# A change to a kernel

A Trainium2 kernel in raw Bass. Each change is traced through the code before it is run; then its result is given, and at the end why.

## The inputs

From the reference program:

~~~python
D_MODEL = 1024
BATCH = 1
SEQ = 2048
DEPTH = 1
DEC_BATCH = 1
DEC_SEQ = 64
PAST_LEN = 128
CHUNK = 64
MIX_WIDTH = D_MODEL
ATTN_WIDTH = MIX_WIDTH // 2
POOL_WIDTH = MIX_WIDTH - ATTN_WIDTH
HEAD_DIM = 64
N_HEADS = ATTN_WIDTH // HEAD_DIM
POOL_WINDOWS = (2, 4, 8, 16)
N_POOL_GROUPS = len(POOL_WINDOWS)
POOL_GROUP = POOL_WIDTH // N_POOL_GROUPS
POOL_HIST = max(POOL_WINDOWS) - 1
Q_BLOCK = 128
EPS = 1e-6
IN_COLS = 4 * ATTN_WIDTH + N_HEADS + 2 * POOL_WIDTH
kernel_name = "fox_pool_hybrid_stream_step"
_drawn_inputs = setup_inputs
def setup_inputs(seed: int = 0) -> dict:
    key = jax.random.key(seed)
    ks = jax.random.split(key, 20)
    f32 = jnp.float32
    D = D_MODEL
    nrm = lambda k, s: jax.random.normal(k, s, f32)
    return {
        "x_prompt": nrm(ks[0], (BATCH, SEQ, D)),
        "x_sample": nrm(ks[1], (DEC_BATCH, DEC_SEQ, D)),
        "c_prompt": nrm(ks[2], (BATCH, D)),
        "c_sample": nrm(ks[3], (DEC_BATCH, D)),
        "cache_k": nrm(ks[4], (DEPTH, DEC_BATCH, PAST_LEN, N_HEADS, HEAD_DIM)),
        "cache_v": nrm(ks[5], (DEPTH, DEC_BATCH, PAST_LEN, N_HEADS, HEAD_DIM)),
        "cache_logf": jax.nn.log_sigmoid(nrm(ks[6], (DEPTH, DEC_BATCH, PAST_LEN, N_HEADS)) + 2.0),
        "state_pool": nrm(ks[7], (DEPTH, DEC_BATCH, POOL_HIST, POOL_WIDTH)),
        "norm_g": 1.0 + 0.05 * nrm(ks[8], (DEPTH, D)),
        "w_ada": 0.3 * D ** -0.5 * nrm(ks[9], (DEPTH, D, 3 * D)),
        "b_ada": 0.02 * nrm(ks[10], (DEPTH, 3 * D)),
        "w_in": D ** -0.5 * nrm(ks[11], (DEPTH, D, IN_COLS)),
        "b_f": 0.1 * nrm(ks[12], (DEPTH, N_HEADS)),
        "w_pool": POOL_GROUP ** -0.5 * nrm(ks[13], (DEPTH, N_POOL_GROUPS, POOL_GROUP, POOL_GROUP)),
        "pool_scale": 1.0 + 0.1 * nrm(ks[14], (DEPTH, POOL_WIDTH)),
        "w_out": MIX_WIDTH ** -0.5 * nrm(ks[15], (DEPTH, MIX_WIDTH, D)),
        "final_g": 1.0 + 0.05 * nrm(ks[16], (D,)),
    }
def setup_inputs(seed=0):
    import zlib
    import numpy as np
    out = dict(_drawn_inputs(seed))
    spreads = {}
    factors = {'cache_k': 8.0, 'cache_v': 8.0, 'cache_logf': 8.0, 'state_pool': 8.0, 'pool_scale': 7.873}
    for name, (base, spread) in spreads.items():
        noise = np.random.default_rng([zlib.crc32(name.encode()), seed]).standard_normal(out[name].shape)
        drawn = base * np.exp(spread * noise) if base else spread * noise
        out[name] = __import__('jax').numpy.asarray(drawn.astype(out[name].dtype))
    for name, factor in factors.items():
        out[name] = (out[name] * factor).astype(out[name].dtype)
    return out
~~~

## The kernel

This version passes the check below. Parts that the changes do not touch are left out, as marked.

~~~python
from contextlib import ExitStack
import concourse.bass as bass
from concourse import mybir
F32 = mybir.dt.float32
F32R = mybir.dt.float32r
BF16 = mybir.dt.bfloat16
ALU = mybir.AluOpType
ACT = mybir.ActivationFunctionType
AX = mybir.AxisListType.X
P = 128
D = 1024
KT = D // P
SEQ = 2048
DEC = 64
PAST = 128
MASK_COLS = DEC + 4 * P
HEADS = 8
DH = 64
# ... lines 19 to 23 left out
T = SEQ + DEC
TC = T + PAST
NQ = SEQ // P
# ... lines 27 to 45 left out
def raw(x):
    return x.bitcast(F32)
class Tile:
    def __init__(self, n, kind, g):
        self.n, self.kind, self.g = n, kind, g
        base = {"K": COL_K, "Q": COL_Q, "U": COL_U, "PG": COL_PG, "AG": COL_AG}[kind]
        self.col = base + g * P
        self.split = kind in ("K", "Q")
# ... lines 54 to 59 left out
        self.j, self.slot, self.turn = j, j % slots, j // slots
# ... lines 61 to 126 left out
ROW_USES = {key: Use(j, ROW_RING) for key, j in ROW_EV.items()}
# ... lines 128 to 132 left out
def load_qk(sp, dram, bufs, h, landed, which=range(QK_PARTS)):
    pair, e = divmod(h, 2)
    lo, hi, top = e * DH, (e + 1) * DH, DH + 4
# ... lines 136 to 142 left out
    for n in which:
        dst, src = parts[n]
        sp.dma_start(raw(dst), src).then_inc(landed, 16)
def stage_project(nc, io, keep, dram):
# ... lines 147 to 151 left out
    with Scope(nc, "prj") as s:
# ... lines 153 to 178 left out
        with Scope(nc, "til") as b:
            wraw = b.sb("wraw", [P, KT, P])
            whi, wlo = [None] * 2, [None] * 2
# ... lines 182 to 197 left out
        (rows_in, const, turned, cols_ok, silu_ok, m_full, m_row, m_col, ab, g_in, gb_in,
         g_full, g_ok, g_out, small_in, w_hi, w_lo, sq, var, rs, nr, xn_ok, xturn, hf_ok,
         hi_ok, lo_ok, v_full, vf_ok, vhi_ok, vlo_ok, cv_in) = (s.sem(n) for n in names)
# ... lines 201 to 214 left out
        cols, ident = keep["cols"], keep["ident"]
# ... lines 216 to 279 left out
        def m_wait(eng, sem, key, ahead):
            eng.wait_ge(sem, M_USES[key].j + ahead)
        def store_v(sp, t):
# ... lines 283 to 286 left out
            sp.dma_start(dram["v"][t, 0:n, :], raw(vs[0:n, b, :, :]).rearrange("p h c -> p (h c)")).then_inc(vs_out[b], 16)
# ... lines 288 to 293 left out
        def store_chunk(sp, ch):
            t, cs = ch.tile, slice(ch.c0, ch.c0 + ch.n)
            if t.split:
                use = HL_USES[ch.i]
                name = "k" if t.kind == "K" else "q"
                sp.wait_ge(free_d, SPLIT_CHUNKS.index(ch.i) + 1)
                sp.dma_start(dram[name][t.g, 0, :, cs], raw(ohi[use.slot][:, 0:ch.n])).then_inc(hl_out[use.slot], 16)
                sp.dma_start(dram[name][t.g, 1, :, cs], raw(olo[use.slot][:, 0:ch.n])).then_inc(hl_out[use.slot], 16)
            elif t.kind == "AG":
                use = F_USES[ch.i]
                sp.wait_ge(free_a, PLAIN_CHUNKS.index(ch.i) + 1)
                sp.dma_start(dram["ag"][t.g, :, cs], of[use.slot][:, 0:ch.n]).then_inc(of_out[use.slot], 16)
        @block.sync
        def _(sp):
# ... lines 308 to 329 left out
            sp.dma_start(dram["v"][NT, :, :], raw(vs[:, b, :, :]).rearrange("p h c -> p (h c)")).then_inc(vs_out[b], 16)
            for t in range(NT):
                if t == GATE_AT:
                    for n in range(4):
                        sp.wait_ge(g_ok, n + 1)
                        sp.dma_start(dram["gate"][:, n * 256:(n + 1) * 256], grow[n]).then_inc(g_out, 16)
# ... lines 336 to 341 left out
            for kind, x in PROJECT_EVENTS:
                if kind == "weights":
                    load_weights(sp, x)
                elif kind == "chunk":
                    if x.i >= 1:
                        store_chunk(sp, TILE_CHUNKS[x.i - 1])
                    if x.i == FETCH_AT:
# ... lines 349 to 351 left out
                        for n in range(2):
                            sp.wait_ge(hl_out[n], 32 * max(HL_USES[k].turn + 1 for k in FIRST_PAIR if HL_USES[k].slot == n))
                    if FETCH_AT <= x.i < FETCH_AT + QK_PARTS:
                        load_qk(sp, dram, keep["qk"], 0, keep["qk0_in"], (x.i - FETCH_AT,))
                elif kind == "state":
                    use = HL_USES["cache"]
                    m_wait(sp, m_free, ("cache", 0), 1)
                    for part, src in enumerate((ohi, olo)):
                        sp.dma_start(dram["k"][:, part, :, T:TC].rearrange("g p c -> p g c"),
                                     raw(src[use.slot][:, :]).rearrange("p (g c) -> p g c", g=PAIRS)).then_inc(hl_out[use.slot], 16)
# ... lines 362 to 387 left out
                elif kind == "z":
# ... lines 389 to 391 left out
                    for part, src in enumerate((ohi, olo)):
                        sp.dma_start(dram["z"][part, PAIRS + g, :, p0:p0 + w], raw(src[use.slot][:, 0:w])).then_inc(hl_out[use.slot], 16)
# ... lines 394 to 401 left out
            for n in range(2):
                sp.wait_ge(hl_out[n], 32 * sum(1 for v in HL_USES.values() if v.slot == n))
                sp.wait_ge(row_out[n], 16 * sum(row_dmas(k) for k, v in ROW_USES.items() if v.slot == n))
        @block.gpsimd
        def _(pool):
# ... lines 407 to 417 left out
            for t in range(NT):
                n = rows_of(t)
                pool.wait_ge(hi_ok, t + 1)
                pool.tensor_tensor(hlo[:, :, t * P:t * P + n], hf[:, t % 2, :].rearrange("p (k c) -> p k c", k=KT)[:, :, 0:n],
                                   raw(hhi[:, :, t * P:t * P + n]), ALU.subtract).then_inc(lo_ok, 1)
# ... lines 423 to 428 left out
            for t in TILES:
                pool.wait_ge(wt_hi, t.n + 1)
                pool.tensor_tensor(wlo[t.n % 2][:, :, :], wraw[:, :, :], raw(whi[t.n % 2][:, :, :]),
                                   ALU.subtract).then_inc(wt_lo, 1)
        @block.tensor
        def _(pe):
            def turn(t):
# ... lines 436 to 446 left out
            def gate():
# ... lines 448 to 455 left out
            def value(t):
                n = rows_of(t)
                pe.wait_ge(hi_ok, t + 1)
# ... lines 459 to 461 left out
                for h, w, split in ((hhi, vhi_w, w_hi), (hhi, vlo_w, w_lo), (hlo, vhi_w, w_lo)):
                    if h is hlo:
                        pe.wait_ge(lo_ok, t + 1)
                    for k in range(KT):
                        if t == 0:
                            pe.wait_ge(split, k + 1 if h is hhi else KT)
# ... lines 468 to 494 left out
            for kind, x in PROJECT_EVENTS:
                key = (kind, x.i if kind in ("chunk", "k_rows") else x)
                if key in M_USES and M_USES[key].j >= M_RING:
                    pe.wait_ge(m_free, M_USES[key].j - M_RING + 1)
                bank = mps[M_USES[key].slot] if key in M_USES else None
                if kind == "chunk":
# ... lines 501 to 504 left out
                    if before in SPLIT_CHUNKS:
                        pe.wait_ge(free_d, SPLIT_CHUNKS.index(before) + 1)
                    elif before >= 0:
                        pe.wait_ge(free_a, PLAIN_CHUNKS.index(before) + 1)
# ... lines 509 to 541 left out
                elif kind == "k_rows":
                    pe.wait_ge(kf_ok, K_CHUNKS.index(x.i) + 1)
# ... lines 544 to 561 left out
        def _(act):
# ... lines 563 to 587 left out
            def high(t):
# ... lines 589 to 592 left out
                act.activation(hhi[:, :, t * P:t * P + n], hf[:, t % 2, :].rearrange("p (k c) -> p k c", k=KT)[:, :, 0:n],
                               ACT.Copy).then_inc(hi_ok, 1)
# ... lines 595 to 610 left out
            def weights(n):
# ... lines 612 to 614 left out
                act.activation(whi[n % 2][:, :, :], wraw[:, :, :], ACT.Copy).then_inc(wt_hi, 1)
# ... lines 616 to 618 left out
            act.activation(sc[:, :], cols[:, ROW_CP:ROW_CP + 2 * KT], ACT.Silu).then_inc(silu_ok, 1)
# ... lines 620 to 651 left out
            for kind, x in PROJECT_EVENTS:
                if kind == "weights":
                    weights(x)
                elif kind == "chunk":
# ... lines 656 to 682 left out
                    if t.split:
                        use = HL_USES[x.i]
                        if use.turn:
                            act.wait_ge(hl_out[use.slot], 32 * use.turn)
                        act.activation(ohi[use.slot][:, 0:x.n], src, ACT.Copy, scale=SCALE if t.kind == "Q" else 1.0).then_inc(split_hi, 1)
                elif kind == "cache":
                    use = HL_USES["cache"]
                    m_wait(act, m_done, ("cache", 0), 1)
                    if use.turn:
                        act.wait_ge(hl_out[use.slot], 32 * use.turn)
# ... lines 693 to 699 left out
                elif kind == "z":
                    use, w = HL_USES[x], PARTS[x[1]][1]
                    m_wait(act, m_free, ("mix", x), 1)
                    act.wait_ge(hl_out[use.slot], 32 * use.turn)
                    act.activation(ohi[use.slot][:, 0:w], row[ROW_USES["z", x].slot][:, 0:w], ACT.Copy).then_inc(z_hi, 1)
        @block.vector
        def _(dve):
            def stats(t):
# ... lines 708 to 710 left out
                dve.tensor_scalar(r[1], r[0], 1.0 / D, EPS, ALU.mult, ALU.add).then_inc(var, 1)
# ... lines 712 to 714 left out
                dve.tensor_scalar(r[4], r[3], r[3], r[1], ALU.mult, ALU.mult).then_inc(nr, 1)
                dve.wait_ge(nr, 3 * t + 1)
                dve.tensor_scalar(r[5], r[4], -0.5, 1.5, ALU.mult, ALU.add).then_inc(nr, 1)
                dve.wait_ge(nr, 3 * t + 2)
                dve.tensor_scalar(r[5], r[5], r[3], None, ALU.mult).then_inc(nr, 1)
            def modulate(t):
# ... lines 721 to 726 left out
                for k in range(KT):
                    dve.tensor_scalar(hf[:, t % 2, k * P:k * P + n], src[:, k * P:k * P + n],
                                      keep["scale"][:, k, which:which + 1], keep["shift"][:, k, which:which + 1],
                                      ALU.mult, ALU.add).then_inc(hf_ok, 1)
# ... lines 731 to 741 left out
            def pool_part(g, p):
# ... lines 743 to 749 left out
                dve.wait_ge(free_a, PLAIN_CHUNKS.index(NCH * tile_of["U", g] + chunk) + 1)
# ... lines 751 to 774 left out
                dve.tensor_tensor(dlo[i % D_RING][:, 0:w], d, raw(dhi[i % D_RING][:, 0:w]), ALU.subtract).then_inc(d_ok, 1)
# ... lines 776 to 779 left out
            dve.tensor_copy(cols[:, :], ada[0][:, 0:NROWS]).then_inc(cols_ok, 1)
            dve.wait_ge(cols_ok, 1)
            dve.tensor_scalar(one_b[:, :], cols[:, ROW_B + KT:ROW_B + 2 * KT], 1.0, None, ALU.add).then_inc(ab, 1)
# ... lines 783 to 790 left out
            for n, (dst, bias) in enumerate(((keep["scale"], one_b[:, :]), (keep["shift"], cols[:, ROW_B:ROW_B + KT]))):
                for q in range(2):
                    ks = slice(4 * q, 4 * q + 4)
                    dve.tensor_tensor(dst[:, ks, :], ada[2 - 2 * n + q][:, 0:KT].rearrange("p (k w) -> p k w", w=2),
                                      bias[:, ks].unsqueeze(2).broadcast_to([P, 4, 2]), ALU.add).then_inc(ab, 1)
            dve.wait_ge(ab, 5)
            dve.tensor_tensor(keep["scale"][:, :, :], keep["scale"][:, :, :],
                              cols[:, ROW_G:ROW_G + KT].unsqueeze(2).broadcast_to(wide), ALU.mult).then_inc(ab, 1)
            dve.wait_ge(ab, 6)
            modulate(0)
            for k in range(KT):
                dve.wait_ge(w_hi, k + 1)
                dve.tensor_tensor(vlo_w[:, k, :], vraw[:, k, :], raw(vhi_w[:, k, :]), ALU.subtract).then_inc(w_lo, 1)
# ... lines 804 to 807 left out
            for t in range(NT):
                if t == GATE_AT:
                    dve.wait_ge(g_full, 1)
                    dve.wait_ge(gb_in, 64)
                    for n in range(4):
                        dve.tensor_tensor(grow[n], xps[GATE_SLOT][QUAD[n], n * 256:(n + 1) * 256], gate_b[n], ALU.add).then_inc(g_ok, 1)
# ... lines 814 to 833 left out
            step(dve.tensor_scalar(q, e, 2.0, None, ALU.add))
            step(dve.reciprocal(ax, q))
            step(dve.tensor_tensor(e, e, ax, ALU.mult))
            step(dve.tensor_tensor(sq_, e, e, ALU.mult))
            step(dve.tensor_scalar(q, sq_, 1.0 / 17, None, ALU.mult))
            for c in ODD:
                step(dve.scalar_tensor_tensor(out=q, in0=q, scalar=c, in1=sq_, op0=ALU.add, op1=ALU.mult))
            step(dve.scalar_tensor_tensor(out=q, in0=q, scalar=1.0, in1=e, op0=ALU.add, op1=ALU.mult))
            step(dve.scalar_tensor_tensor(out=lf[:, 0:NT, :], in0=q.rearrange("p (h t) -> p t h", t=NT), scalar=-2.0,
                                          in1=mn.rearrange("p (h t) -> p t h", t=NT), op0=ALU.mult, op1=ALU.add))
            for h in range(HEADS):
                last = dve.tensor_tensor_scan(cum[:, 1:NQ, h], one[:, 0:NQ - 1], lf[:, 0:NQ - 1, h], 0.0, ALU.mult, ALU.add)
            last.then_inc(f_ok, 1)
            for kind, x in PROJECT_EVENTS:
                if kind == "chunk" and x.tile.split:
                    use = HL_USES[x.i]
                    dve.wait_ge(split_hi, SPLIT_CHUNKS.index(x.i) + 1)
                    dve.scalar_tensor_tensor(out=olo[use.slot][:, 0:x.n], in0=acc[x.i % ACC_RING][:, 0:x.n],
                                             scalar=SCALE if x.tile.kind == "Q" else 1.0, in1=raw(ohi[use.slot][:, 0:x.n]),
                                             op0=ALU.mult, op1=ALU.subtract).then_inc(free_d, 1)
                elif kind == "cache":
                    use = HL_USES["cache"]
                    dve.wait_ge(z_hi, 1)
                    dve.tensor_tensor(olo[use.slot][:, :], mps[M_USES["cache", 0].slot][:, :], raw(ohi[use.slot][:, :]),
                                      ALU.subtract).then_inc(m_free, 1)
# ... lines 859 to 865 left out
                elif kind == "f_turn":
                    bank = mps[M_USES["f_turn", 0].slot]
                    dve.wait_ge(f_hi, 2)
                    for n, ps in ((0, slice(0, P)), (1, slice(0, 2 * HEADS))):
                        src, hi = bank[ps, n * P:(n + 1) * P], raw(fhi[ps, n, :])
                        dve.tensor_scalar(fr[ps, 1, n, :], hi, -1.0, None, ALU.mult).then_inc(f_part, 1)
                        dve.tensor_tensor(fr[ps, 0, n, :], src, hi, ALU.subtract).then_inc(f_part, 1)
                        last = dve.scalar_tensor_tensor(out=fr[ps, 2, n, :], in0=src, scalar=-1.0, in1=hi, op0=ALU.mult, op1=ALU.add)
                        last.then_inc(m_free if n else f_part, 1)
                elif kind == "k_rows":
                    use, key = ROW_USES["k_rows", x.i], ("k_rows", x.i)
                    m_wait(dve, m_done, key, 1)
                    if row_free(key):
                        dve.wait_ge(row_out[use.slot], row_free(key))
                    if row_z(key):
                        dve.wait_ge(z_lo, row_z(key))
                    for b, n, count in k_groups(x):
                        bs = slice(b * P, (b + count) * P)
                        last = dve.tensor_copy(row[use.slot][0:n, bs], mps[M_USES[key].slot][0:n, bs])
                    last.then_inc(m_free, 1)
                elif kind == "pool":
                    if x == (0, 0):
# ... lines 888 to 892 left out
                        dve.tensor_tensor(wplo[:, :, :], wp, raw(wphi[:, :, :]), ALU.subtract).then_inc(wp_ok, 1)
                        dve.wait_ge(wp_ok, 2)
                    pool_part(*x)
                elif kind == "z":
                    g, p = x
                    (p0, w), key = PARTS[p], ("mix", x)
# ... lines 899 to 901 left out
                    dve.wait_ge(free_a, PLAIN_CHUNKS.index(NCH * tile_of["PG", g] + chunk) + 1)
                    m_wait(dve, m_done, key, 1)
# ... lines 904 to 907 left out
                    dve.scalar_tensor_tensor(out=zf, in0=mps[M_USES[key].slot][:, 0:w], scalar=cols[:, ROW_PS + g:ROW_PS + g + 1],
                                             in1=gsc[:, p0:p0 + w], op0=ALU.mult, op1=ALU.mult).then_inc(m_free, 1)
                    dve.wait_ge(z_hi, 2 + g * NP + p)
                    dve.tensor_tensor(olo[hl.slot][:, 0:w], zf, raw(ohi[hl.slot][:, 0:w]), ALU.subtract).then_inc(z_lo, 1)
                elif kind == "tails":
                    use, key = ROW_USES["tails", x], ("tails", x)
                    m_wait(dve, m_done, key, 1)
                    if row_free(key):
                        dve.wait_ge(row_out[use.slot], row_free(key))
                    if row_z(key):
                        dve.wait_ge(z_lo, row_z(key))
                    dve.tensor_copy(row[use.slot][0:HIST, :], mps[M_USES[key].slot][0:HIST, :]).then_inc(m_free, 1)
class Step:
    def __init__(self, index, head, groups):
        self.index, self.head, self.groups = index, head, groups
# ... lines 923 to 927 left out
        self.step, self.row, self.m, self.q0 = step, row, m, q0
# ... lines 929 to 932 left out
        self.step, self.c, self.row, self.m, self.part, self.w0, self.n = step, c, row, m, part, w0, n
class Unit:
    def __init__(self, step, out, c, tile, w0, keys, q0, width, skip):
        self.step, self.out, self.c, self.tile, self.w0, self.keys = step, out, c, tile, w0, keys
        self.q0, self.width, self.skip, self.n = q0, width, skip, width - skip
        self.dec = tile >= NQ
        self.first = self.last = False
class Out:
    def __init__(self, step, q0, width):
        self.step, self.q0, self.width, self.cols = step, q0, width, slice(q0, q0 + width)
NR = NQ + 1
PIECE = 1024
STEP_GROUPS = ((0, 1), (2,), (3,))
NG = len(STEP_GROUPS)
STEPS = [Step(NG * h + n, h, groups) for h in range(HEADS) for n, groups in enumerate(STEP_GROUPS)]
BLOCKS, PIECES, UNITS, OUTS = [], [], [], []
def put(table, own, item):
    item.i = len(table)
    table.append(item)
# ... lines 952 to 957 left out
def plan(st):
    for c in st.groups:
        for row in range(4 * c + 3, 4 * c - 1, -1):
            keys = (row + 1) * P
            starts = list(range(0, keys, 512))
            for b, k in enumerate(starts):
                put(BLOCKS, st.blocks, Block(st, row, P, row * P, k, k, min(512, keys - k), b, (row % 4) * P, b == len(starts) - 1))
            for part, k in enumerate(range(0, keys, PIECE)):
                put(PIECES, st.pieces, Piece(st, c, row, P, part, k, min(PIECE, keys - k)))
        if c == 0:
            put(BLOCKS, st.blocks, Block(st, NQ, DEC, SEQ, 0, SEQ, DEC + PAST, 0, 0, True))
            put(PIECES, st.pieces, Piece(st, c, NQ, DEC, 0, 0, DEC + PAST))
    for c in st.groups:
        out = put(OUTS, st.outs, Out(st, 512 * c, 512))
        for kt in key_tiles(c):
            put(UNITS, st.units, Unit(st, out, c, kt, kt * P, P, 512 * c, 512, max(0, kt - 4 * c) * P))
        if c == 0:
            out = put(OUTS, st.outs, Out(st, SEQ, DEC))
            put(UNITS, st.units, Unit(st, out, c, NQ + 1, DEC, PAST, SEQ, DEC, 0))
            put(UNITS, st.units, Unit(st, out, c, NQ, 0, DEC, SEQ, DEC, 0))
    for n, u in enumerate(st.units):
        u.first = n == 0 or st.units[n - 1].out is not u.out
        u.last = n == len(st.units) - 1 or st.units[n + 1].out is not u.out
        if u.last:
            u.out.last_unit = u
for _st in STEPS:
    plan(_st)
class Slice:
    def __init__(self, k):
        self.i = k
W_OUT = [Slice(k) for k in range(KT)]
# ... lines 989 to 994 stand in the diff
LAST_PIECE = {u.i: max(p.i for p in u.step.pieces if p.c == u.c and (p.row == NQ) == u.dec and p.w0 <= u.w0) for u in UNITS}
ROW_END = {(b.step.index, b.row): b.i for b in BLOCKS if b.last}
# ... lines 997 to 1018 stand in the diff
        at = self.at
        if kind == "turn":
            return max(at("exp", LAST_PIECE[x.i]), self.turned(x.i - T_RING))
        if kind == "value":
            return max(self.halved(x.i), at("add", x.out.i - O_RING) if x.first else 0, self.arrived(x, x.c))
        if kind == "score" and engine == "PE":
            return at("copied", x.i - S_RING)
        if kind == "score":
            return max(at("score", x.i), at("turn", STEPS[x.step.index - 2].units[-1].i) if x.step.index >= 2 else 0)
# ... lines 1028 to 1039 stand in the diff
            return max(at("value", x.last_unit.i), at("add", x.i - O_RING))
        if kind == "low":
            return at("high", x.i)
        if kind == "add":
            return at("out", x.i)
        if kind == "w_high":
            return at("score", BLOCKS[-1].i)
        if kind == "w_low":
            return at("w_high", x.i)
        return at("exp", x.pieces[-1].i)
    def cost(self, engine, kind, x):
# ... lines 1051 to 1059 stand in the diff
            return 275 + 83 * x.n // 100, 170
        if kind in ("w_high", "w_low"):
            return (930 if kind == "w_high" else 1130), 150
        if kind == "den":
            return 300, 130
        return (165 if kind == "score" and x.last else 65) + 207 * (x.width if kind == "add" else x.n) // 200, 130
    def run(self):
        tables = {(e, k): self.tables.get(k, BLOCKS) for e, kinds in self.PRIORITY.items() for k in kinds}
        todo = sum(len(t) for t in tables.values())
        for _ in range(todo):
            best = None
            for (engine, kind), table in tables.items():
                n = self.next.get((engine, kind), 0)
                if n < len(table):
                    begin = max(self.free[engine], self.ready(engine, kind, table[n]))
                    key = (begin, self.PRIORITY[engine].index(kind))
                    if best is None or key < best[0]:
                        best = (key, engine, kind, table[n])
            (begin, _), engine, kind, x = best
            cost, latency = self.cost(engine, kind, x)
            self.free[engine] = begin + cost
            if engine == "PE":
                self.short = kind == "turn"
            name = "copied" if (engine, kind) == ("DVE", "score") else kind
            self.end[name, x.index if kind == "den" else x.i] = begin + cost + latency
            self.next[engine, kind] = self.next.get((engine, kind), 0) + 1
            self.order[engine].append((kind, x))
        return self.order
ORDER = Plan().run()
def mask_of(x):
    at = 0 if x.row == NQ else DEC + 3 * P - x.mask0
    return slice(at, at + x.n)
def stage_finish(nc, io, keep, dram):
    KQ = DH + 4
    NB, NU, NO = len(BLOCKS), len(UNITS), len(OUTS)
    with Scope(nc, "att") as s:
        o_raw, o_lo = keep["o_raw"], keep["o_lo"]
        with Scope(nc, "ohi") as a:
            o_hi = a.sb("w", [P, KT, D], F32R)
        qk = [keep["qk"], (s.sb("qa1", [P, T], F32R), s.sb("qb1", [KQ, T], F32R),
                           s.sb("ka1", [P, TC], F32R), s.sb("kb1", [KQ, TC], F32R))]
        qa, qb, ka, kb = ([x[n] for x in qk] for n in range(4))
        with Scope(nc, "gat") as a:
            gate = a.sb("gate", [P, 2, D])
            st_ = a.sb("st", [P, 6, NT])
        vt = [s.sb(f"vt{e}", [P, NQ + 2, P], F32R) for e in range(2)]
        SIZES = (4 * 512 + 4 * 1024 + DEC + PAST, 4 * 1536, 4 * SEQ)
        ARENA = SIZES[0] + SIZES[2]
# ... lines 1108 to 1117 left out
        whi = [s.sb(f"whi{n}", [P, 512], F32R) for n in range(W_RING)]
        wlo = [s.sb(f"wlo{n}", [P, 512], F32R) for n in range(W_RING)]
        wf = [s.sb(f"wf{n}", [P, 512]) for n in range(F_UNITS)]
        top = s.sb("top", [P, 2, NR, 4])
        nm = s.sb("nm", [P, 2, NR])
        den = s.sb("den", [P, 2, NR, 2])
        rec = s.sb("rec", [P, 2, NR])
        tmp = s.sb("tmp", [P, 2, 512])
        att = s.sb("att", [P, T])
        rb = [s.sb(f"rb{n}", [P, 512]) for n in range(2)]
        ag = [s.sb(f"ag{n}", [P, 512]) for n in range(2)]
        zhi = [s.sb(f"zhi{n}", [P, 512], F32R) for n in range(2)]
        zlo = [s.sb(f"zlo{n}", [P, 512], F32R) for n in range(2)]
        sps = [s.ps(f"sps{n}", [P, 512]) for n in range(S_RING)]
# ... lines 1132 to 1135 left out
        names = ("s_full", "s_free", "row_ok", "exp_ok", "t_full", "hi_ok", "lo_ok", "val_ok", "low_out", "out_ok",
                 "den_sum", "rec_ok", "p_hi", "p_ok", "g_mul", "g_hi", "g_z", "g_lo")
        (s_full, s_free, row_ok, exp_ok, t_full, hi_ok, lo_ok, val_ok, low_out, out_ok,
         den_sum, rec_ok, p_hi, p_ok, g_mul, g_hi, g_z, g_lo) = (s.sem(n) for n in names)
        rd_out, rb_in, z_out = ([s.sem(f"{n}{e}") for e in range(2)] for n in ("rd_out", "rb_in", "z_out"))
# ... lines 1141 to 1153 left out
        FIRST_UNITS = [next(u.i for u in UNITS if u.c == c) for c in range(4)]
# ... lines 1155 to 1157 left out
        def weights(st, row, w0, n):
            at = {0: 512 * row, 1: 4 * 512 + (row % 4) * 1024, 2: (row % 4) * 1536, 3: (row % 4) * 2048, 4: 4 * 512 + 4 * 1024}[row // 4]
            at += ARENA - SIZES[st.index % NG] if st.index % 2 else 0
            return wts[0:DEC if row == NQ else P, at + w0:at + w0 + n]
        def rows_done(st):
            return sum(sum(b.last for b in x.blocks) for x in STEPS[:st.index + 1])
        def gates(out):
            return NS * out.step.pair + out.i % NS
        def load_v(sp, h):
            e = h % 2
            v = dram["v"][:, :, bass.ts(h, P)]
            sp.dma_start(raw(vt[e][0:DEC, :, :]), v[:, 0:DEC].rearrange("t p c -> p t c")).then_inc(v_in[e], 16)
            for a, b in ((0, NQ), (NQ + 1, NQ + 2)):
                sp.dma_start(raw(vt[e][DEC:P, a:b, :]), v[a:b, DEC:P].rearrange("t p c -> p t c")).then_inc(v_in[e], 16)
        def load_first_v(eng, c):
            v = dram["v"][:, :, 0:P]
            eng.dma_start(raw(vt[0][:, 4 * c:4 * c + 4, :]), v[4 * c:4 * c + 4].rearrange("t p c -> p t c")).then_inc(v0_in[c], 16)
            if c == 0:
                eng.dma_start(raw(vt[0][0:DEC, NQ, :]), v[NQ, 0:DEC]).then_inc(v0_in[c], 16)
                eng.dma_start(raw(vt[0][:, NQ + 1, :]), v[NQ + 1]).then_inc(v0_in[c], 16)
        def recs(st):
            return 16 * sum(len(x.groups) + (0 in x.groups) - (1 in x.groups) for x in STEPS[:st.index + 1] if x.e == st.e)
        def rec_out(sp, st):
            sp.wait_ge(rec_ok, st.index + 1)
# ... lines 1182 to 1186 left out
        def gate_in(sp, st):
            sp.wait_ge(rd_out[0], 16 * NRD * (st.pair + 1))
            sp.wait_ge(rd_out[1], recs(st))
            for out in st.outs:
                n = gates(out)
                if n >= 2:
                    sp.wait_ge(g_lo, n - 1)
                sp.dma_start(ag[n % 2][:, 0:out.width], dram["ag"][st.pair, :, out.cols]).then_inc(rb_in[n % 2], 16)
                for e in range(2):
                    sp.dma_start(rb[n % 2][halves(e)[0], 0:out.width],
                                 dram["rden"][2 * st.pair + e, out.cols].partition_broadcast(DH)).then_inc(rb_in[n % 2], 16)
                if n >= 1:
                    gate_out(sp, n - 1)
        def gate_out(sp, n):
            out = [x for x in OUTS if x.step.e == 1][n]
            sp.wait_ge(g_lo, n + 1)
            for part, z in enumerate((zhi, zlo)):
                sp.dma_start(dram["z"][part, out.step.pair, :, out.cols], raw(z[n % 2][:, 0:out.width])).then_inc(z_out[n % 2], 16)
        def z_gate(t):
            order = [out.q0 for out in OUTS if out.step.pair == PAIRS - 1 and out.step.e == 1]
            return LAST + order.index(SEQ if t == NQ else 512 * (t // 4))
        def load_token(sp, t):
# ... lines 1209 to 1211 left out
            sp.wait_ge(z_out[g % 2], 32 * (g // 2 + 1))
            for part, (z, z_pair) in enumerate(((zh, 0), (zl, 1))):
                sp.dma_start(raw(z[b][:, :, 0:n]), dram["z"][z_pair, :, :, c0:c0 + n].rearrange("k p c -> p k c")).then_inc(z_in[b], 16)
# ... lines 1215 to 1218 left out
        def _(sp):
            for c in range(4):
                load_first_v(sp, c)
            for n in range(F_RING):
                sp.wait_ge(keep["of_out"][n], 16 * sum(1 for k, v in F_USES.items() if v.slot == n and k not in ("cache", "state")
# ... lines 1224 to 1226 left out
            for st in STEPS:
                if st is STEPS[-1]:
                    sp.wait_ge(t_full, STEPS[-2].units[-1].i + 1)
# ... lines 1230 to 1232 left out
                at = st.index % NG
                if at == NG - 1 and st.head + 2 < HEADS:
# ... lines 1235 to 1241 left out
                elif at == 0 and st.head >= 1:
                    sp.wait_ge(val_ok, STEPS[st.index - 1].units[-1].i + 1)
                    if st.head < HEADS - 1:
                        load_v(sp, st.head + 1)
                    else:
                        for which in range(2):
                            sp.dma_start(gate[:, which, :], dram["gate"][which].partition_broadcast(P)).then_inc(p_in, 16)
# ... lines 1249 to 1256 left out
            for n in range(2):
                sp.wait_ge(z_out[n], 32 * (NS * PAIRS // 2))
        @block.tensor
        def _(pe):
            for kind, x in ORDER["PE"]:
                st = x.step
                h, e = st.head, st.e
                if kind == "score":
# ... lines 1265 to 1268 left out
                    if x.i >= S_RING:
                        pe.wait_ge(s_free, x.i - S_RING + 1)
# ... lines 1271 to 1275 left out
                elif kind == "turn":
                    need = max(p.i for p in st.pieces if p.c == x.c and (p.row == NQ) == x.dec and p.w0 <= x.w0)
                    pe.wait_ge(exp_ok, need + 1)
                    if x.i - T_RING in POOL_UNITS:
                        pe.wait_ge(hi_ok, x.i - T_RING + 1)
# ... lines 1281 to 1290 left out
                elif kind == "value":
# ... lines 1292 to 1296 left out
                    if x.first and x.out.i >= O_RING:
                        pe.wait_ge(out_ok, x.out.i - O_RING + 1)
                    if x.i in POOL_UNITS:
                        pe.wait_ge(p_ok, POOL_UNITS.index(x.i) + 1)
# ... lines 1301 to 1303 left out
                    b = x.i % W_RING
                    for part in (whi, wlo):
                        mm = pe.matmul(bank[:, x.skip:x.width], vt[e][0:x.keys, x.tile, :],
                                       part[b][0:x.keys, x.skip:x.width],
                                       start=(x.first and part is whi), stop=(x.last and part is wlo))
                    mm.then_inc(val_ok, 1)
            pe.wait_ge(s_free, NB)
            pe.wait_ge(lo_ok, dve_units(NU - 1))
            for t, n in enumerate(W):
# ... lines 1313 to 1317 left out
                for k, halves_ in turns:
                    if t == 0:
                        pe.wait_ge(w_lo, k + 1)
                    for m in halves_:
                        cols = slice(m * 512, (m + 1) * 512)
                        out = acc[b][m][0:n, :]
                        pe.matmul(out, zh[b][:, k, 0:n], o_hi[:, k, cols], start=(k == 0), stop=False)
                        pe.matmul(out, zh[b][:, k, 0:n], o_lo[:, k, cols], start=False, stop=False)
                        mm = pe.matmul(out, zl[b][:, k, 0:n], o_hi[:, k, cols], start=False, stop=(k == KT - 1))
# ... lines 1327 to 1329 left out
        def _(act):
            for kind, x in ORDER["ACT"]:
                if kind == "w_high":
# ... lines 1333 to 1338 left out
                if kind == "exp":
                    act.wait_ge(row_ok, rows_done(st) - sum(b.last for b in st.blocks) + 1
                                + [b.row for b in st.blocks if b.last].index(x.row))
                    if x.i == st.pieces[0].i and st.index >= 2 * NG:
                        act.wait_ge(rec_ok, st.index - 2 * NG + 1)
                    w = weights(st, x.row, x.w0, x.n)
                    act.activation(w, w, ACT.Exp, bias=nm[0:x.m, e, x.row:x.row + 1],
                                   accum_out=den[0:x.m, e, x.row, x.part:x.part + 1]).then_inc(exp_ok, 1)
                elif kind == "high" and x.i in POOL_UNITS:
                    r = POOL_UNITS.index(x.i)
                    act.wait_ge(t_full, x.i + 1)
                    if r >= F_UNITS:
                        act.wait_ge(p_ok, r - F_UNITS + 1)
                    act.activation(wf[r % F_UNITS][:, :], tps[x.i % T_RING][:, :], ACT.Copy).then_inc(hi_ok, 1)
                elif kind == "high":
                    act.wait_ge(t_full, x.i + 1)
                    if x.i >= W_RING:
                        act.wait_ge(val_ok, x.i - W_RING + 1)
                    act.activation(whi[x.i % W_RING][0:x.keys, x.skip:x.width], tps[x.i % T_RING][0:x.keys, x.skip:x.width],
                                   ACT.Copy).then_inc(hi_ok, 1)
                elif kind == "out":
                    b = x.i % O_RING
                    main, low = halves(e)
                    act.wait_ge(val_ok, x.last_unit.i + 1)
                    if x.i >= O_RING:
                        act.wait_ge(out_ok, x.i - O_RING + 1)
                    act.activation(tmp[main, b, 0:x.width], ops[b][low, 0:x.width], ACT.Copy).then_inc(low_out, 1)
# ... lines 1366 to 1379 left out
        def _(dve):
            for kind, x in ORDER["DVE"]:
                if kind == "w_low":
                    dve.wait_ge(w_hi, x.i + 1)
                    dve.tensor_tensor(o_lo[:, x.i, :], o_raw[:, x.i, :], raw(o_hi[:, x.i, :]), ALU.subtract).then_inc(w_lo, 1)
                    continue
                st = x.step if kind != "den" else x
                e = st.e
                if kind == "score":
                    dve.wait_ge(s_full, x.i + 1)
                    if x is st.blocks[0] and st.index >= 2:
                        dve.wait_ge(t_full, STEPS[st.index - 2].units[-1].i + 1)
                    w, src, most = weights(st, x.row, x.w0, x.n), sps[x.i % S_RING][0:x.m, 0:x.n], top[0:x.m, e, x.row, x.b:x.b + 1]
                    if not x.last:
                        dve.tensor_scalar(w, src, 1.0, None, ALU.mult, ALU.max, accum_out=most).then_inc(s_free, 1)
                    else:
                        dve.tensor_tensor_reduce(w, src, keep["mask"][0:x.m, mask_of(x)], 1.0, LOWEST, ALU.add, ALU.max,
# ... lines 1397 to 1400 left out
                elif kind == "low":
                    b = x.i % W_RING
                    dve.wait_ge(hi_ok, x.i + 1)
                    dve.tensor_tensor(wlo[b][0:x.keys, x.skip:x.width], tps[x.i % T_RING][0:x.keys, x.skip:x.width],
                                      raw(whi[b][0:x.keys, x.skip:x.width]), ALU.subtract).then_inc(lo_ok, 1)
                elif kind == "add":
# ... lines 1407 to 1409 left out
                    if st.pair >= 1:
                        dve.wait_ge(g_lo, gates(x) - NS + 1)
                    dve.tensor_tensor(att[main, x.cols], ops[b][main, 0:x.width], tmp[main, b, 0:x.width],
                                      ALU.add).then_inc(out_ok, 1)
                elif kind == "den":
                    r = x.rows
                    dve.wait_ge(exp_ok, x.pieces[-1].i + 1)
                    if x.index % NG == 0 and x.head >= 2:
                        dve.wait_ge(rd_out[e], 16 * NRD * (x.head // 2))
                    if x.index % NG >= 1:
                        dve.tensor_tensor(den[:, e, r, 0], den[:, e, r, 0], den[:, e, r, 1], ALU.add).then_inc(den_sum, 1)
                        dve.wait_ge(den_sum, 2 * x.head + x.index % NG)
                    else:
                        dve.reciprocal(rec[0:DEC, e, NQ:NR], den[0:DEC, e, NQ:NR, 0])
                    dve.reciprocal(rec[:, e, r], den[:, e, r, 0]).then_inc(rec_ok, 1)
            dve.wait_ge(p_in, 32)
            for t, n in enumerate(W):
                b = t % 2
                which = 0 if t < NQ else 1
                for m in range(2):
                    cols = slice(m * 512, (m + 1) * 512)
                    dve.wait_ge(full_h[m], t + 1)
                    dve.tensor_tensor(y[0:n, b, cols], acc[b][m][0:n, :], gate[0:n, which, cols], ALU.mult).then_inc(yg, 1)
                dve.wait_ge(x_in[b], 16 * (t // 2 + 1))
                for m in range(2):
                    cols = slice(m * 512, (m + 1) * 512)
                    dve.wait_ge(yg, 2 * t + m + 1)
                    dve.tensor_tensor(y[0:n, b, cols], y[0:n, b, cols], xr[0:n, b, cols], ALU.add).then_inc(yr, 1)
                r = [st_[0:n, i, t:t + 1] for i in range(6)]
                dve.wait_ge(sq, t + 1)
                dve.tensor_scalar(r[1], r[0], 1.0 / D, EPS, ALU.mult, ALU.add).then_inc(var, 1)
                dve.wait_ge(var, 2 * t + 1)
                dve.reciprocal(r[2], r[1]).then_inc(var, 1)
                dve.wait_ge(rs, t + 1)
                dve.tensor_scalar(r[4], r[3], r[3], r[1], ALU.mult, ALU.mult).then_inc(nr, 1)
                dve.wait_ge(nr, 3 * t + 1)
                dve.tensor_scalar(r[5], r[4], -0.5, 1.5, ALU.mult, ALU.add).then_inc(nr, 1)
                dve.wait_ge(nr, 3 * t + 2)
                dve.tensor_scalar(r[4], r[5], r[3], None, ALU.mult).then_inc(nr, 1)
                dve.wait_ge(nr, 3 * t + 3)
                if t == 0:
                    dve.wait_ge(fg_in, 16)
                if t >= 2:
                    dve.wait_ge(y_out[b], 16 * (t // 2))
                dve.scalar_tensor_tensor(out=o[0:n, b, :], in0=y[0:n, b, :], scalar=r[4], in1=fg[0:n, :],
                                         op0=ALU.mult, op1=ALU.mult).then_inc(o_ok, 1)
# ... lines 1456 to 1485 stand in the diff
        ("k_prompt", (1, 1, SEQ, HEADS, DH)), ("v_prompt", (1, 1, SEQ, HEADS, DH)), ("logf_prompt", (1, 1, SEQ, HEADS)),
        ("pool_prompt", (1, 1, HIST, A)),
        ("k_sample", (1, 1, DEC, HEADS, DH)), ("v_sample", (1, 1, DEC, HEADS, DH)), ("logf_sample", (1, 1, DEC, HEADS)),
        ("pool_sample", (1, 1, HIST, A))]
_SCRATCH = {"v": [NQ + 2, P, HEADS * P], "k": [PAIRS, 2, P, TC], "q": [PAIRS, 2, P, T], "ag": [PAIRS, P, T],
            "fqp": [4, HEADS, SEQ], "fqd": [4, HEADS, DEC], "fkp": [4, HEADS, SEQ], "fkd": [4, HEADS, DEC + PAST],
            "gate": [2, D], "z": [2, KT, P, T], "rden": [HEADS, T]}
def build(nc, io):
    dram = {n: nc.dram_tensor(f"scratch_{n}", s, F32, kind="Internal").ap() for n, s in _SCRATCH.items()}
    with Scope(nc, "keep") as s:
        keep = {
            "ident": s.sb("ident", [P, P]),
            "cols": s.sb("cols", [P, NROWS]),
            "shift": s.sb("shift", [P, KT, 2]), "scale": s.sb("scale", [P, KT, 2]),
        }
        with Scope(nc, "sqr") as a:
            keep["junk"] = a.sb("junk", [P, D], BF16)
        keep["mask"] = s.sb("mask", [P, MASK_COLS])
        with Scope(nc, "val") as a:
            keep["vhi_w"] = a.sb("vhi_w", [P, KT, VC], F32R)
            keep["vlo_w"] = a.sb("vlo_w", [P, KT, VC], F32R)
        with Scope(nc, "til") as b:
            keep["wphi"] = b.sb("wphi", [P, GROUPS, P], F32R)
            keep["wplo"] = b.sb("wplo", [P, GROUPS, P], F32R)
            keep["u"] = b.sb("u", [P, U_ALL])
            with Scope(nc, "fgt") as f:
                keep["lx"] = f.sb("lx", [P, 5, NT * HEADS])
                keep["cum"] = f.sb("cum", [P, NT + 1, HEADS])
                keep["fs"] = f.sb("fs", [P, NQ * HEADS + 2 * HEADS])
# ... lines 1515 to 1524 left out
        with Scope(nc, "raw") as a:
# ... lines 1526 to 1553 left out
~~~

## The check

Each version is built for the chip and then run in the instruction-level simulator with its race detector on. The run must end, and the outputs must be finite and agree with the reference within bounds. A version can fail by a data race, a semaphore race, a deadlock, NaN or inf, wrong values, a read of memory that it has not written, or a refusal by the build. The simulator fills memory that was never written with NaN and refuses most reads of bytes that still belong to an earlier tile. The race detector takes semaphore waits and drains, with what follows from them, as order. Queue order serves between TensorE's matmuls and transposes, except in the row-tile case below; on another engine it does not order a compute instruction's write after an earlier compute instruction's read, whatever the distance. It also counts as data races, when nothing orders them, two engines on one PSUM bank and 32-partition quadrant, reads included; two matmuls from different row tiles of one tiling mode into one bank and quadrant; and two Pool instructions in which different Q7 cores both read or both write the same 16 partitions, the cores being counted from each operand's start partition. A wait on an engine's compute instruction covers its earlier compute instructions. Most reads of SBUF or PSUM bytes last written under another tensor's name are refused, padding included.

## Change 1, to the kernel above

~~~diff
--- before.py
+++ after.py
@@ -989,6 +989,7 @@
 S_RING, T_RING, W_RING, O_RING = 3, 3, 6, 2
 F_UNITS = 2
 POOL_UNITS = [u.i for u in UNITS if u.i % 5 == 4 and not u.dec and not u.skip]
+GATED = [out for out in OUTS if out.step.e == 1]
 GATE_LAG = 9000
 def dve_units(i):
     return i + 1 - sum(j <= i for j in POOL_UNITS)
@@ -997,22 +998,22 @@
 NEVER = 1 << 40
 class Plan:
     PRIORITY = {"PE": ("turn", "score", "value"), "ACT": ("out", "high", "exp", "w_high"), "DVE": ("low", "add", "score", "den", "w_low"),
-                "POOL": ("split", "gate")}
+                "POOL": ("p_high", "p_low", "g_lo", "g_z", "g_hi", "g_mul")}
     def __init__(self):
         self.end, self.next = {}, {}
         self.free = {"PE": 0, "ACT": 0, "DVE": 0, "POOL": 0}
         self.order = {"PE": [], "ACT": [], "DVE": [], "POOL": []}
         self.short = False
         self.tables = {"turn": UNITS, "value": UNITS, "high": UNITS, "out": OUTS,
-                       "low": [u for u in UNITS if u.i not in POOL_UNITS], "split": [u for u in UNITS if u.i in POOL_UNITS],
-                       "gate": [out for out in OUTS if out.step.e == 1], "add": OUTS, "exp": PIECES, "den": STEPS,
+                       "low": [u for u in UNITS if u.i not in POOL_UNITS], "p_high": [UNITS[i] for i in POOL_UNITS],
+                       "p_low": [UNITS[i] for i in POOL_UNITS], "g_mul": GATED, "g_hi": GATED, "g_z": GATED, "g_lo": GATED, "add": OUTS, "exp": PIECES, "den": STEPS,
                        "w_high": W_OUT, "w_low": W_OUT}
     def at(self, what, i):
         return self.end.get((what, i), NEVER) if i >= 0 else 0
     def turned(self, i):
         return self.at("high" if i in POOL_UNITS else "low", i)
     def halved(self, i):
-        return self.at("split" if i in POOL_UNITS else "low", i)
+        return self.at("p_low" if i in POOL_UNITS else "low", i)
     def arrived(self, x, c):
         return 3000 + 700 * c if x.step.head == 0 else 0
     def ready(self, engine, kind, x):
@@ -1028,12 +1029,14 @@
         if kind == "high":
             if x.i in POOL_UNITS:
                 r = POOL_UNITS.index(x.i)
-                return max(at("turn", x.i), at("split", POOL_UNITS[r - F_UNITS]) if r >= F_UNITS else 0)
+                return max(at("turn", x.i), at("p_low", POOL_UNITS[r - F_UNITS]) if r >= F_UNITS else 0)
             return max(at("turn", x.i), at("value", x.i - W_RING))
-        if kind == "split":
+        if kind == "p_high":
             return max(at("high", x.i), at("value", x.i - W_RING))
-        if kind == "gate":
+        if kind == "g_mul":
             return max(at("add", x.i), at("den", x.step.index) + GATE_LAG)
+        if kind in ("p_low", "g_hi", "g_z", "g_lo"):
+            return at({"p_low": "p_high", "g_hi": "g_mul", "g_z": "g_mul", "g_lo": "g_z"}[kind], x.i)
         if kind == "exp":
             return at("copied", ROW_END[x.step.index, x.row])
         if kind == "out":
@@ -1051,9 +1054,9 @@
         if kind == "turn":
             return 90 * (1 if x.dec else 4 - x.skip // P) + 20, 200
         if kind == "value" or (kind == "score" and engine == "PE"):
-            return 24 + 6 * x.n // 7 + (80 if self.short else 0), 200
-        if kind in ("split", "gate"):
-            return (2500 if kind == "split" else 4600), 170
+            return 24 + 9 * x.n // 10 + (80 if self.short else 0), 200
+        if engine == "POOL":
+            return 1150, 100
         if kind in ("high", "out"):
             return 75 + 83 * (x.n if kind == "high" else x.width) // 100, 170
         if kind == "exp":
@@ -1456,30 +1459,37 @@
         @block.gpsimd
         def _(pool):
             for kind, x in ORDER["POOL"]:
-                if kind == "split":
+                if kind in ("p_high", "p_low"):
                     r, b = POOL_UNITS.index(x.i), x.i % W_RING
-                    pool.wait_ge(hi_ok, x.i + 1)
-                    if x.i >= W_RING:
-                        pool.wait_ge(val_ok, x.i - W_RING + 1)
-                    pool.tensor_copy(whi[b][:, :], wf[r % F_UNITS][:, :]).then_inc(p_hi, 1)
-                    pool.wait_ge(p_hi, r + 1)
-                    pool.tensor_tensor(wlo[b][:, :], wf[r % F_UNITS][:, :], raw(whi[b][:, :]), ALU.subtract).then_inc(p_ok, 1)
+                    if kind == "p_high":
+                        pool.wait_ge(hi_ok, x.i + 1)
+                        if x.i >= W_RING:
+                            pool.wait_ge(val_ok, x.i - W_RING + 1)
+                        pool.tensor_copy(whi[b][:, :], wf[r % F_UNITS][:, :]).then_inc(p_hi, 1)
+                    else:
+                        pool.wait_ge(p_hi, r + 1)
+                        pool.tensor_tensor(wlo[b][:, :], wf[r % F_UNITS][:, :], raw(whi[b][:, :]), ALU.subtract).then_inc(p_ok, 1)
                     continue
-                out, cols = x, x.cols
-                n = gates(out)
-                hi, lo = zhi[n % 2][:, 0:out.width], zlo[n % 2][:, 0:out.width]
-                a, r = ag[n % 2][:, 0:out.width], rb[n % 2][:, 0:out.width]
-                pool.wait_ge(rb_in[n % 2], 48 * (n // 2 + 1))
-                pool.tensor_tensor(a, a, r, ALU.mult).then_inc(g_mul, 1)
-                pool.wait_ge(out_ok, out.i + 1)
-                pool.wait_ge(g_mul, n + 1)
-                if n >= 2:
-                    pool.wait_ge(z_out[n % 2], 32 * (n // 2))
-                pool.tensor_tensor(hi, a, att[:, cols], ALU.mult).then_inc(g_hi, 1)
-                pool.tensor_tensor(r, a, att[:, cols], ALU.mult).then_inc(g_z, 1)
-                pool.wait_ge(g_hi, n + 1)
-                pool.wait_ge(g_z, n + 1)
-                pool.tensor_tensor(lo, r, raw(hi), ALU.subtract).then_inc(g_lo, 1)
+                n, cols = gates(x), x.cols
+                hi, lo = zhi[n % 2][:, 0:x.width], zlo[n % 2][:, 0:x.width]
+                a, r = ag[n % 2][:, 0:x.width], rb[n % 2][:, 0:x.width]
+                if kind == "g_mul":
+                    pool.wait_ge(rb_in[n % 2], 48 * (n // 2 + 1))
+                    pool.tensor_tensor(a, a, r, ALU.mult).then_inc(g_mul, 1)
+                elif kind == "g_hi":
+                    pool.wait_ge(out_ok, x.i + 1)
+                    pool.wait_ge(g_mul, n + 1)
+                    if n >= 2:
+                        pool.wait_ge(z_out[n % 2], 32 * (n // 2))
+                    pool.tensor_tensor(hi, a, att[:, cols], ALU.mult).then_inc(g_hi, 1)
+                elif kind == "g_z":
+                    pool.wait_ge(out_ok, x.i + 1)
+                    pool.wait_ge(g_mul, n + 1)
+                    pool.tensor_tensor(r, a, att[:, cols], ALU.mult).then_inc(g_z, 1)
+                else:
+                    pool.wait_ge(g_hi, n + 1)
+                    pool.wait_ge(g_z, n + 1)
+                    pool.tensor_tensor(lo, r, raw(hi), ALU.subtract).then_inc(g_lo, 1)
 _IN = ["x_prompt", "x_sample", "c_prompt", "c_sample", "cache_k", "cache_v", "cache_logf", "state_pool",
        "norm_g", "w_ada", "b_ada", "w_in", "b_f", "w_pool", "pool_scale", "w_out", "final_g"]
 _OUT = [("y_prompt", (1, SEQ, D)), ("y_sample", (1, DEC, D)),
~~~

### Trace

1. The hunks, in order.
   - Hunk 1 adds `GATED`, the outs whose step has `e == 1`.
   - Hunk 2 replaces the Pool kinds `split` and `gate` by `("p_high", "p_low", "g_lo", "g_z", "g_hi", "g_mul")`, gives each kind a table, and makes `halved` read `p_low`.
   - Hunk 3 gives the new kinds their ready times in the plan.
   - Hunk 4 sets the Pool cost to 1150 with latency 100, and changes the PE value/score cost to `24 + 9 * x.n // 10`.
   - Hunk 5 turns the gpsimd body into one instruction per planned item. It touches `whi`, `wlo`, `wf`, `zhi`, `zlo`, `ag`, `rb` and `att`, and the semaphores `hi_ok`, `val_ok`, `p_hi`, `p_ok`, `rb_in`, `g_mul`, `g_hi`, `g_z`, `g_lo`, `out_ok` and `z_out`.

2. Names and definitions. `OUTS` is filled by `plan` before `GATED` is built, and `GATED` stands above `class Plan`. `UNITS[i] for i in POOL_UNITS` yields the same units as the old comprehension. Every kind that `run` visits in `PRIORITY["POOL"]` has a table, so no kind falls back to `BLOCKS`.

3. Splitter pair. `p_high` for pool unit r waits `hi_ok` and `val_ok`, then writes `whi[b]`. `p_low` waits `p_hi, r + 1`, then writes `wlo[b]`. Can `p_low(r)` be placed ahead of `p_high(r)`? Its ready time is `at("p_high", x.i)`, which is `NEVER` until `p_high` has been planned. Can `p_high(r+1)` go between them? If so it writes another slot, since the pool units are at least 5 apart and a ring reuse waits for `val_ok` at `x.i - W_RING + 1`. The reuse of `wlo[b]` comes after that wait on the same queue, and that value matmul has read both parts. For `wf[r % 2]`, ACT waits `p_ok, r - F_UNITS + 1`, and `p_low(r-2)` itself waited for `p_hi(r-2)`, so both readers are done. This pair is ordered.

4. Gate data hazards. `g_mul(n)` reads `r` and writes `a`. `g_z(n)` overwrites `r` after `pool.wait_ge(g_mul, n + 1)`. `g_hi(n)` writes `zhi[n % 2]` after the `z_out` wait. `g_lo(n)` waits for both `g_hi` and `g_z`, then writes `zlo`. The refill of `ag` and `rb` waits `g_lo, n - 1`, which means that gate n-2 has finished all four operations. `att` is rewritten only after `g_lo`. Memory order therefore holds wherever the instructions run. All operands are SBUF, so Pool may use them.

5. Queue order is now free. The old body issued mul, hi, z and lo of one out in a row. Now `ORDER["POOL"]` decides, and the emitted `g_lo(n)` contains

   `pool.wait_ge(g_hi, n + 1)`
   `pool.wait_ge(g_z, n + 1)`

   Only the Pool queue increments `g_hi`, once per `g_hi` item. If `g_lo(n)` stands before `g_hi(n)` in that queue, the first wait can never be met: a sequence of instructions behind a blocked wait is not reached, and the Trainium skill's GPSIMD and PSUM pages call that queue a strict FIFO. Question: does the plan forbid that placement?

6. The plan's edges are `{"p_low": "p_high", "g_hi": "g_mul", "g_z": "g_mul", "g_lo": "g_z"}`. `g_lo` depends on `g_z` alone; no edge to `g_hi` exists. The priority tuple puts `g_lo` first among the gate kinds, then `g_z`, then `g_hi`. Only timing can save it.

7. Lone gate, pool otherwise idle, `g_mul(n)` at t:
   - Pool is free at t+1150, and `g_z` and `g_hi` are ready at t+1250.
   - Both would begin at t+1250; `g_z` wins by priority, leaving Pool free at t+2400 and `g_z` ending at t+2500.
   - `g_hi` can begin at 2400 and `g_lo` at 2500. `run` takes the earlier begin, so `g_hi` goes first.
   
   The order mul, z, hi, lo is sound, by a margin of just the 100 of latency.

8. Two gates ready together. Step group `(0, 1)` has three outs in the order c=0, decoder, c=1. They share one `den`, so that term of `ready` is equal. The decoder out's two units come directly after the four c=0 units and are 64 wide, costing 24+57=81 per value and 110 per turn, so its add may well follow closely. With `g_mul(n+1)` ready by t+1150:
   - t: mul(n). t+1150: mul(n+1), since z(n) is ready only at 1250.
   - t+2300: z(n), ending at 3550, Pool free at 3450.
   - t+3450: z(n+1) was ready at 2400 and hi(n) at 1250. Both begin at 3450, lo(n) only at 3550. `g_z` outranks `g_hi`, so z(n+1) is taken; free at 4600.
   - t+4600: lo(n) and hi(n) both begin at 4600. `g_lo` outranks `g_hi`, so lo(n) is taken.
   
   The emitted queue is mul(n), mul(n+1), z(n), z(n+1), lo(n), with hi(n) behind lo(n). The wait `g_hi >= n + 1` is never met.

9. Second route, through the splitters. With gate n alone, if a `p_high` or `p_low` is ready when `g_z(n)` frees the queue, it outranks `g_hi(n)`. After its 1150, `g_lo(n)` has long been ready and outranks `g_hi(n)` too. `p_low` is also ready 100 after `p_high` frees the queue, so a waiting `g_z` slips between them and lands in this pattern. Pool units occur at every fifth index, decoder and skipped units excepted, over eight heads, and there are five outs for each of four pairs, 20 gates. All 20 would have to miss both routes.

10. Could the plan differ enough to avoid it? The exact times need a full run of the planner. The new PE cost shifts times but adds no edge. One inversion anywhere suffices.

11. Another cyclic risk: `g_mul(n+2)` waits for `rb_in`, whose DMA waits for `g_lo(n)`. The plan has no edge there either. Since `g_mul` has the lowest priority it usually follows `g_lo(n)`; this is a weaker suspicion than step 8.

12. Consequences of the stall. `g_lo` stops, so `gate_out` on SP waits at `sp.wait_ge(g_lo, n + 1)`. Later pool units never reach `p_ok`, and PE's value waits on it. Nothing outside Pool can raise `g_hi`.

13. Weighing. Steps 3 and 4 show no race. Steps 6, 8 and 9 show an inverted static queue order that is very probable over 20 gates, and any inversion stops the kernel on every schedule. The forecast is a deadlock.

Verdict before the run: it deadlocks (chance of passing: 5 in 100).

### Result

The version deadlocked.

~~~text
DeadlockException: Deadlock detected!
simulate(): machine quiescent with 46 timeline(s) still parked — deadlock:
  core 0 I-11909: parked on SemWait { wait: SyncWait { sync_type: semaphore, id: 192, ant_name: Some("att_val_ok"), wait_mode: sem_ge_imm, wait_value: Some(60), wait_reg: None }, receive_overhead_ns: 8 }
  core 0 I-13676: parked on SemWait { wait: SyncWait { sync_type: semaphore, id: 185, ant_name: Some("att_s_full"), wait_mode: sem_ge_imm, wait_value: Some(86), wait_reg: None }, receive_overhead_ns: 7 }
  core 0 I-15453: parked on SemWait { wait: SyncWait { sync_type: semaphore, id: 200, ant_name: Some("att_g_hi"), wait_mode: sem_ge_imm, wait_value: Some(1), wait_reg: None }, receive_overhead_ns: 8 }
[cut]
~~~

## Trying a fix

Steps 6, 8 and 9 found it: the parked `att_g_hi` wait for 1 is `g_lo(0)` queued before `g_hi(0)`. Planning `g_lo` needs both producers. Step 11's missing edge is the same slip: `g_mul(n)` needs `g_lo(n-2)`, because its refill waits for that.

~~~diff
--- before.py
+++ after.py
@@ -1035,7 +1035,10 @@
             return max(at("high", x.i), at("value", x.i - W_RING))
         if kind == "g_mul":
-            return max(at("add", x.i), at("den", x.step.index) + GATE_LAG)
-        if kind in ("p_low", "g_hi", "g_z", "g_lo"):
-            return at({"p_low": "p_high", "g_hi": "g_mul", "g_z": "g_mul", "g_lo": "g_z"}[kind], x.i)
+            n = GATED.index(x)
+            return max(at("add", x.i), at("den", x.step.index) + GATE_LAG, at("g_lo", GATED[n - 2].i) if n >= 2 else 0)
+        if kind == "g_lo":
+            return max(at("g_hi", x.i), at("g_z", x.i))
+        if kind in ("p_low", "g_hi", "g_z"):
+            return at({"p_low": "p_high", "g_hi": "g_mul", "g_z": "g_mul"}[kind], x.i)
         if kind == "exp":
             return at("copied", ROW_END[x.step.index, x.row])
~~~

An unplanned producer gives `NEVER`, so `g_lo(n)` now follows both `g_hi(n)` and `g_z(n)`, and `g_mul(n)` follows `g_lo(n-2)`. Both edges point backwards and close no cycle in the plan. Counts, buffers and waits stay as they were. The remaining risk is SP, which the plan does not model: for its waits before `gate_in` it has the `add` and `den` terms of `g_mul` and `GATE_LAG`, and the reordered queues could expose one of them. The old kernel relied on the same margin, so a pass is likely. Chance of passing: 83 in 100.

The patched version passed the check.

The run confirms that the two new edges together remove the deadlock. It was not made on a chip, and no run tested the `g_mul` edge alone. The patch cures the fault. It forbids only placing `g_lo(n)` before `g_hi(n)` and `g_mul(n)` before `g_lo(n-2)`, and neither order could ever have worked. DVE's `add` still waits for `g_lo` with no planner edge. What the forecast says of SP's waits before `gate_in` rests on left-out lines.

## Why change 1 failed

A wait must not stand ahead of its only increment on one in-order queue. The rule comes from the code, together with the Trainium skill's PSUM page, which calls the GpSimdE queue strict FIFO. Before the change the old body issued mul, hi, z and lo of one out in that order, whatever the planner chose. A chip would hang as well, since the skill's debugging page lists unsatisfiable semaphore waits as a cause.

The trace in hindsight. The forecast was right. Steps 6, 8 and 9 decided it. The times of steps 7 and 8 recount correctly.

For step 5, the strict FIFO of the GpSimdE queue is stated on the PSUM and TensorE pages.

Step 3 is incomplete: the unit six after a Pool unit is not a Pool unit, so DVE rewrites that `wlo` slot. It is ordered through `hi_ok` and ACT's `val_ok` wait.

Step 8 assumed gates ready together and four c=0 units (`key_tiles` is left out). The result settles step 10's doubt at gate 0, not which route was taken. The patched version adds step 11's missing edge; no run showed that it was needed.

To carry over. When a fused instruction sequence is split into separately planned items on one in-order queue, check that the planner cannot place a wait ahead of a same-queue item that it needs, directly or through another engine. An edge or a chain of edges ensures this; without one, priorities and ties can put the wait first.
